# Transformer block: two FFNs around merged softmax attention and gated linear attention

A Trainium2 kernel in Tile, and a series of changes to it. Each change is traced through the code, then its result is given.

The kernel runs a first FFN over three token chunks, a mixing stage of softmax attention and a chunked gated recurrence, a merge, and a second FFN. Weights are staged in `st`, split into high and low `w` tiles, and multiplied in three matmuls per term that accumulate in PSUM. Attention works through 32 units, interleaving `prob_T`, `att_v`, the next unit's `softmax` and filler projections. The recurrence computes decay products in `prep`, builds masked score blocks `ST` in `mix`, and sums its matmuls in `head_out`. Tracked reads and writes give the waits between engines, and rotating slots and PSUM banks bound how far work runs ahead.

## The inputs

The reference program's inputs, by name, type and shape:

~~~text
x: float32 [1, 1024, 1024]
c: float32 [1, 1024]
ctx: float32 [1, 256, 1024]
c_ctx: float32 [1024]
w_mod: float32 [1, 1024, 9216]
b_mod: float32 [1, 9216]
norm_pre: float32 [1, 3, 1024]
norm_post: float32 [1, 3, 1024]
ffn_w_gate: float32 [1, 2, 1024, 2816]
ffn_w_up: float32 [1, 2, 1024, 2816]
ffn_w_down: float32 [1, 2, 2816, 1024]
w_in: float32 [1, 1024, 5376]
q_norm: float32 [1, 64]
k_norm: float32 [1, 64]
hg_lower_bound: float32 [2, 2, 512]
hg_norm: float32 [1, 128]
w_att_out: float32 [1, 512, 1024]
w_hg_out: float32 [1, 512, 1024]
w_o: float32 [1, 1024, 1024]
~~~

## The kernel

This version passes the check below. Parts that the changes do not touch are left out, as marked.

~~~python
from contextlib import ExitStack
import concourse.bass as bass
import concourse.tile as tile
from concourse import mybir
from concourse.masks import make_identity
from concourse._compat import with_exitstack
F32 = mybir.dt.float32
R = mybir.dt.float32r
U8 = mybir.dt.uint8
I32 = mybir.dt.int32
BF16 = mybir.dt.bfloat16
AF = mybir.ActivationFunctionType
ALU = mybir.AluOpType
AX = mybir.AxisListType
PSUM = bass.MemoryType.PSUM
DRAM = bass.MemoryType.DRAM
P = 128
D = 1024
KT = D // P
SEQ = 1024
NCTX = 256
T = SEQ + NCTX
DFF = 2816
NF = DFF // P
EPS = 1e-6
RSQRT_SEED = float(0x5F3759DF)
CHUNK = 64
NQH = 8
NKV = 2
HD = 64
NKT = T // P
KV_W = 128
HG_SCALE = 128 ** -0.5
ATT_SCALE = HD ** -0.5
HGH = 4
TOK_COLS = ((0, 256), (256, 512), (512, 768), (1280, 1536), (1536, 1792))
COL_COLS = ((768, 1280), (1792, 5376))
B_HQ, B_FF, B_FB, B_G, B_GA, B_GB = 0, 4, 8, 12, 16, 24
CH = ((0, 512), (512, 512), (1024, 256))
LAST = ((1, 256, 256),)
TAIL = 256
FULL = tuple((i, 0, n) for i, (_, n) in enumerate(CH))
def f32(ap):
    return ap.bitcast(F32)
@with_exitstack
def hybrid_block(ctx: ExitStack, tc: tile.TileContext, xT, cc, cols, w_mod, w_gate, w_up, w_down, w_tok, w_col,
# ... lines 47 to 49 left out
    const = ctx.enter_context(tc.tile_pool(name="const", bufs=1))
    up = ctx.enter_context(tc.tile_pool(name="u", bufs=1))
    stp = ctx.enter_context(tc.tile_pool(name="stage", bufs=3))
    dram = ctx.enter_context(tc.tile_pool(name="dram", bufs=1, space=DRAM))
    uc_ctx = ExitStack()
    ucp = uc_ctx.enter_context(tc.tile_pool(name="uc", bufs=1, side="right"))
    ident = const.tile([P, P], F32, name="ident")
    make_identity(nc, ident)
    ident_r = const.tile([P, P], R, name="ident_r")
    dve.tensor_copy(ident_r, ident)
    ones = const.tile([P, P], F32, name="ones")
    dve.memset(ones, 1.0)
    x1T = dram.tile([D, T], F32, name="x1T")
    x2T = dram.tile([D, SEQ], F32, name="x2T")
    q_d = dram.tile([SEQ, 512], F32, name="q_d")
    oatt_d = dram.tile([512, SEQ], F32, name="oatt_d")
    ohg_d = dram.tile([512, SEQ], F32, name="ohg_d")
    hq_d = dram.tile([512, SEQ], F32, name="hq_d")
    hg_d = dram.tile([512, SEQ], F32, name="hg_d")
    hv_d = dram.tile([T, 512], F32, name="hv_d")
    f_d = [dram.tile([512, T], F32, name=f"f{i}_d") for i in range(2)]
    gate_d = [dram.tile([D, SEQ], F32, name=f"gate{i}_d") for i in range(2)]
    uh = [(up if i < 2 else ucp).tile([P, KT, n], R, name=f"uh{i}") for i, (_, n) in enumerate(CH)]
    ul = [(up if i < 2 else ucp).tile([P, KT, n], R, name=f"ul{i}") for i, (_, n) in enumerate(CH)]
    def load_w(wp, src, a, eng=dve):
        st = stp.tile([P, 1024], F32, name="st")
        sp.dma_start(out=st, in_=src)
        hi = wp.tile([P, 1024], R, name="w")
        lo = wp.tile([P, 1024], R, name="w")
        act.copy(hi, st)
        eng.tensor_tensor(lo, st, f32(hi), op=ALU.subtract)
        return (hi.rearrange("p (a b) -> p a b", a=a), lo.rearrange("p (a b) -> p a b", a=a))
    def rows_p(ap):
        return ap.rearrange("(a p) b -> p a b", p=P)
    def term(ps, t, first, last):
        lh, ll, rh, rl = t
        pe.matmul(ps, lh, rh, start=first, stop=False)
        pe.matmul(ps, lh, rl, start=False, stop=False)
        pe.matmul(ps, ll, rh, start=False, stop=last)
    def mm3(ps, terms):
        for i, t in enumerate(terms):
            term(ps, t, i == 0, i == len(terms) - 1)
    def evac(k, dst, src):
        if k % 2:
            dve.tensor_copy(dst, src)
        else:
            act.copy(dst, src)
    col = const.tile([P, 137], F32, name="col")
# ... lines 98 to 100 left out
    lb = const.tile([P, 2, HGH], F32, name="lb")
    oml = const.tile([P, 2, HGH], F32, name="oml")
    le = const.tile([P, 2, 2, HGH], F32, name="le")
    mods = const.tile([P, 9, KT, 2], F32, name="mods")
    gpre = const.tile([P, 3, KT, 2], F32, name="gpre")
    gpost = const.tile([P, 3, KT, 2], F32, name="gpost")
# ... lines 107 to 117 left out
    def finish_mod(m, ds, ss):
        i, kind = divmod(m, 3)
        shape = [P, ds.stop - ds.start, ss.stop - ss.start]
        def wide(v):
            return v[:, ds].unsqueeze(2).broadcast_to(shape)
# ... lines 123 to 126 left out
        elif kind == 2:
            dve.scalar_tensor_tensor(gpost[:, i, ds, ss], md, 1.0 if i == 1 else 0.5, wide(npost[:, i]),
                                     op0=ALU.mult, op1=ALU.mult)
    def dot(st, junk, row, out):
        dve.scalar_tensor_tensor(junk, st, 1.0, row, op0=ALU.mult, op1=ALU.mult, accum_out=out)
    def mod_first(d, s, st, split=False):
        for m in (1, 0):
            t = st()
# ... lines 135 to 142 left out
    def mod_stream(ms, junkp):
        halves = []
        def step(m, d):
            ss = range(2 if m < 5 else 1)
            st = stp.tile([P, D], F32, name="st")
            sp.dma_start(out=st, in_=w_mod[m * KT + d])
            if d == 0:
                halves[:] = [const.tile([P, 2, KT], F32, name="mh", bufs=2)]
            for e in range(2):
                for s in ss:
                    part = st[:, e * 512:(e + 1) * 512]
                    to = halves[0][:, s, d:d + 1] if e else mods[:, m, d, s:s + 1]
                    dot(part, part if s == ss[-1] else junkp(), crow[s][:, e * 512:(e + 1) * 512], to)
            if d == KT - 1:
                for s in ss:
                    dve.tensor_tensor(mods[:, m, :, s], mods[:, m, :, s], halves[0][:, s], op=ALU.add)
                finish_mod(m, slice(0, KT), slice(0, len(ss)))
        return [(lambda m=m, d=d: step(m, d)) for m in ms for d in range(KT)]
    def rsqrt(r, src, width):
        w = const.tile([P, 32], F32, name="nw", bufs=4)
# ... lines 163 to 171 left out
    class Norms:
        def __init__(self, tp, psp, nacc=2, nsq=2, nxt=3, ndg=2, dgw=256, dg='dg'):
            self.dg = dg
            self.tp, self.psp, self.bufs, self.dgw = tp, psp, dict(acc=nacc, sq=nsq, xt=nxt, dg=ndg), dgw
            self.todo = []
        def tile(self, name, n):
            return self.tp.tile([P, self.dgw if name == "dg" else 512], F32, name=name, bufs=self.bufs[name])[:, 0:n]
        def bank(self):
            return self.psp.tile([P, 512], F32, name="cb")
        def columns(self, accs, n, width):
            nt = n // P
            ps = self.bank()
            for g in range(nt):
                for j, acc in enumerate(accs):
                    pe.matmul(ps[:, g:g + 1], acc[:, g * P:(g + 1) * P], ones[:, 0:1], start=(j == 0),
                              stop=(j == len(accs) - 1))
            r = const.tile([P, 4], F32, name="rc", bufs=4)[:, 0:nt]
            rsqrt(r, ps[:, 0:nt], width)
            return r
        def diag(self, accs, n, width):
            r = self.columns(accs, n, width)
            dg = self.tile(self.dg, n)
            for g in range(n // P):
                dve.tensor_scalar(dg[:, g * P:(g + 1) * P], ident, r[:, g:g + 1], None, op0=ALU.mult)
            return dg
        def spread(self, dg, n):
            ps = self.bank()[:, 0:n]
            for g in range(n // P):
                pe.matmul(ps[:, g * P:(g + 1) * P], ones, dg[:, g * P:(g + 1) * P], start=True, stop=True)
            return ps
        def squares(self, y, c0, n, j, acc):
            yj = y[:, 2 * j:2 * j + 2, c0:c0 + n]
            sq = (acc if j == 0 else self.tile("sq", 2 * n)).rearrange("p (a b) -> p a b", a=2)
            act.activation(sq, yj, AF.Square)
            if j:
                a3 = acc.rearrange("p (a b) -> p a b", a=2)
                dve.tensor_tensor(a3, a3, sq, op=ALU.add)
        def chain(self, sub, y, post, src, dst, pre):
# ... lines 210 to 213 left out
            def halves(acc):
                return [acc[:, 0:n], acc[:, n:2 * n]]
            acc = self.tile("acc", 2 * n)
# ... lines 217 to 222 left out
            acc = self.tile("acc", 2 * n) if pre is not None else None
            for j in range(nj):
                xt = self.tile("xt", 2 * n).rearrange("p (a b) -> p a b", a=2)
# ... lines 226 to 234 left out
            if pre is not None:
# ... lines 236 to 240 left out
                for j in range(nj):
# ... lines 242 to 248 left out
                    pool.tensor_tensor(ul[i][:, 2 * j:2 * j + 2, c0:c0 + n], yj, f32(hj), op=ALU.subtract)
        def add(self, *args, **kw):
            g = self.chain(*args, **kw)
            self.todo.append([g, next(g), args[0][0]])
        def pump(self):
            for it in list(self.todo):
                it[1] -= 1
                if it[1] < 0:
                    try:
                        it[1] = next(it[0])
                    except StopIteration:
                        self.todo.remove(it)
        def drain(self, chunks=(0, 1, 2)):
            while any(it[2] in chunks for it in self.todo):
                self.pump()
    def ffn(which, chunks, heads, ends, ys, wp, hp, psA, psB, finish, start, pump, tasks=(), before=lambda sub: None):
# ... lines 265 to 267 left out
        def work():
            slots[1] += 1
            while slots[0] - len(tasks) < min(slots[0], slots[0] * slots[1] / slots[2]):
                tasks.pop(0)()
        def gu(ws, sub, k_outer=False, pump=None):
            i, c0, n = sub
            cs_ = slice(c0, c0 + n)
            acc = [[psA.tile([P, 512], F32, name="bank")[:, 0:n] for _ in range(2)] for _ in ws]
            if k_outer:
# ... lines 277 to 279 left out
            for j, e, k in order:
                w = ws[j][e]
                term(acc[j][e], (w[0][:, k, :], w[1][:, k, :], uh[i][:, k, cs_], ul[i][:, k, cs_]), k == 0, k == KT - 1)
                if k_outer:
                    if j == len(ws) - 1 and e == 1:
                        pump()
                elif k == KT - 1 and pump:
                    for _ in range(n // 256):
                        pump()
            hs = []
            for pg, pu in acc:
                sl = hp.tile([P, 512], F32, name="sl", bufs=2)[:, 0:n]
                hh, hl = [hp.tile([P, 512], R, name="h")[:, 0:n] if i < 2 else hp.tile([P, 256], R, name="hc", bufs=4)
# ... lines 293 to 300 left out
        def down(ws, hs, sub, d, first, urgent=False):
            i, c0, n = sub
            py = psB.tile([P, 512], F32, name="y")[:, 0:n]
            mm3(py, [(w[0][:, d, :], w[1][:, d, :], h[0], h[1]) for w, h in zip(ws, hs)])
            yd = ys[i][:, d, c0:c0 + n]
            with tc.high_priority(None if urgent else 0):
                if first:
                    act.copy(yd, py)
                else:
                    dve.tensor_tensor(yd, py, yd, op=ALU.add)
        def gcol(wsrc, f, eng=dve):
            return load_w(wp, wsrc[which, f], KT, eng)
        def row(f):
            return load_w(wp, w_down[which, f], KT)
        def block(b, todo):
            fs = (2 * b, 2 * b + 1)
            hs = {sub[0]: [] for sub in todo}
            for f in fs:
                w = (gcol(w_gate, f), gcol(w_up, f))
                for sub in todo:
                    hs[sub[0]] += gu([w], sub, pump=pump)
                    work()
            ws = [row(f) for f in fs]
            for d in range(0, KT, 2):
                for sub in todo:
                    for e in range(2):
                        down(ws, hs[sub[0]], sub, d + e, b == 0)
                for _ in range(2):
                    pump()
                    work()
        def block_by_chunk(b, todo):
            fs = (2 * b, 2 * b + 1)
            eng = pool if b == 0 and which == 0 else dve
            gw = [(gcol(w_gate, f, eng), gcol(w_up, f, eng if f == fs[0] else dve)) for f in fs]
            ws = []
            for j, sub in enumerate(todo):
                if b == 0 and j == 0:
                    start(sub[0])
                if b == nblk - 1:
                    before(sub)
                hs = gu(gw, sub, k_outer=(b == 0), pump=pump)
                ws = ws or [row(f) for f in fs]
                if b == 0 and j + 1 < len(todo):
                    start(todo[j + 1][0])
                for d in range(KT):
                    down(ws, hs, sub, d, b == 0, b == nblk - 1)
                    if d % 4 == 3:
                        for _ in range(sub[2] // 256):
                            pump()
                if b:
                    for j in range(0, sub[2], 256):
                        finish((sub[0], sub[1] + j, 256))
# ... lines 353 to 363 left out
    w1 = w1_ctx.enter_context(tc.tile_pool(name="w1", bufs=10))
    np_ = n1_ctx.enter_context(tc.tile_pool(name="ffn1n", bufs=1, side="right"))
    psN = n1_ctx.enter_context(tc.tile_pool(name="ps1c", bufs=2, space=PSUM, side="right"))
    nrm = Norms(np_, psN, dg='sq')
    ys = [None] * 3
    for i, cm in ((1, n1_ctx), (0, y1_ctx), (2, y1_ctx)):
        yp = cm.enter_context(tc.tile_pool(name=f"ffn1y{i}", bufs=1, side="right"))
        ys[i] = yp.tile([P, KT, CH[i][1]], F32, name=f"y{i}")
    with f1_ctx:
        hp = f1_ctx.enter_context(tc.tile_pool(name="ffn1", bufs=8))
        psA = f1_ctx.enter_context(tc.tile_pool(name="ps1a", bufs=4, space=PSUM))
        psB = f1_ctx.enter_context(tc.tile_pool(name="ps1y", bufs=2, space=PSUM))
        def sl(n):
            return hp.tile([P, 512], F32, name="sl", bufs=2)[:, 0:n]
        crow = [hp.tile([P, D], F32, name=f"crow{s}", bufs=1) for s in range(2)]
        rows = {}
        def fetch(i):
            o, n = CH[i]
            for j in range(KT // 2):
                sp.dma_start(out=ys[i][:, 2 * j:2 * j + 2, :], in_=rows_p(xT[2 * j * P:(2 * j + 2) * P, o:o + n]))
        def row_norms(i):
            n = CH[i][1]
            acc = nrm.tile("acc", n)
            for d in range(KT):
                sq = acc if d == 0 else nrm.tile("sq", n)
# ... lines 389 to 392 left out
            rows[i] = nrm.tile("acc", n)
            act.copy(rows[i], ps)
        def build_u(i, before):
            o, n = CH[i]
            s = 1 if i == 2 else 0
            for d in range(KT):
                before(d)
                u32 = nrm.tile("xt", n) if i in (2,) else sl(n)
                h = uh[i][:, d, :]
                pool.tensor_tensor(u32, ys[i][:, d, :], rows[i], op=ALU.mult)
                act.activation(u32, u32, AF.Identity, bias=mods[:, 0, d, s:s + 1], scale=gpre[:, 0, d, s:s + 1])
                act.copy(h, u32)
                pool.tensor_tensor(ul[i][:, d, :], u32, f32(h), op=ALU.subtract)
        spare = ys[2].rearrange("p a b -> p (a b)").rearrange("p (t d) -> p t d", d=D)
        turn = [0]
        def stage():
            return stp.tile([P, D], F32, name="st")
        def next_spare():
            turn[0] += 1
            return spare[:, turn[0] % 2] if turn[0] % 3 else stage()
# ... lines 413 to 416 left out
                def before(d):
                    mod_first(d, 0, next_spare)
                    if d == 4:
                        fetch(1)
                    if d == 7:
                        row_norms(1)
# ... lines 423 to 427 left out
                def before(d):
                    if d == 4:
                        row_norms(2)
                    mod_first(d, 1, stage)
# ... lines 432 to 434 left out
        sp.dma_start(out=crow[0], in_=cc[0:1].partition_broadcast(P))
        sp.dma_start(out=col, in_=cols)
        act.activation(crow[0], crow[0], AF.Silu)
        fetch(0)
        def finish1(sub):
            nrm.add(sub, ys[sub[0]], 0, xT, x1T, 1)
        tasks = mod_stream((2, 3, 4, 5, 6, 7, 8), lambda: nrm.tile("sq", 512))
        ffn(0, FULL, ((1, FULL[0:2]), (1, FULL[2:3])),
# ... lines 443 to 445 left out
    y1_ctx.close()
    def tok_cols(wp, j, eng=dve):
        return [load_w(wp, w_tok[j, e], 4, eng) for e in range(2)]
    def proj_tok(ps, ws, i, t):
        a = ws[0][0].shape[1]
        ts = slice(t * P, (t + 1) * P)
        mm3(ps, [(uh[i][:, k, ts], ul[i][:, k, ts], ws[k // a][0][:, k % a, :], ws[k // a][1][:, k % a, :])
                 for k in range(KT)])
    def proj_T(ps, w, i):
        mm3(ps, [(w[0][:, k, :], w[1][:, k, :], uh[i][:, k, :], ul[i][:, k, :]) for k in range(KT)])
    class Fillers:
        def __init__(self, wp, ep, psF, eng=dve, alt=True):
            self.alt = alt
            self.eng, self.loads, self.loaded = eng, [], 0
            self.wp, self.ep, self.psF, self.todo, self.done, self.total = wp, ep, psF, [], 0, 0
        def bank(self):
            return self.psF.tile([P, 512], F32, name="fb")
        def stage(self):
            return self.ep.tile([P, 512], F32, name="ft", bufs=2)
        def cols(self, blk, j, dst, chunks):
            box = []
            def load():
                box.append(load_w(self.wp, w_col[blk + j], KT, self.eng))
            def one(i):
                o, n = CH[i]
                ps = self.bank()[:, 0:n]
                proj_T(ps, box[0], i)
                t = self.stage()[:, 0:n]
                with tc.high_priority():
                    evac(i if self.alt else 0, t, ps)
                sp.dma_start(out=dst[j * P:(j + 1) * P, o:o + n], in_=t)
            self.add(load, [(lambda i=i: one(i)) for i in chunks])
        def hv(self, c0):
            box = []
            def load():
                box.append(tok_cols(self.wp, 3 + c0 // 256, self.eng))
            def one(i, t):
                ps = self.bank()[:, 0:256]
                proj_tok(ps, box[0], i, t)
                s = self.stage()[:, 0:256]
                with tc.high_priority():
                    evac(t, s, ps)
                o = CH[i][0] + t * P
                sp.dma_start(out=hv_d[o:o + P, c0:c0 + 256], in_=s)
            self.add(load, [(lambda i=i, t=t: one(i, t)) for i in range(3) for t in range(CH[i][1] // P)])
        def add(self, load, items):
            g = len(self.loads)
            self.loads.append(load)
            self.todo += [(g, it) for it in items]
        def prefetch(self, g):
            while self.loaded <= min(g, len(self.loads) - 1):
                self.loads[self.loaded]()
                self.loaded += 1
        def next(self):
            g, it = self.todo.pop(0)
            self.prefetch(g + 1)
            it()
        def upto(self, frac):
            self.total = max(self.total, len(self.todo) + self.done)
            while self.todo and self.done < self.total * frac:
                self.done += 1
                self.next()
    def head_rms(tp, v, nh, gain, cs, out):
        w = 2 * nh * HD
        sq = tp.tile([P, 512], F32, name="sq", bufs=2)[:, 0:w]
        sq4 = sq.rearrange("p (t h d) -> p t h d", t=2, d=HD)
        act.activation(sq4, v, AF.Square)
        ss = const.tile([P, 16], F32, name="ssh", bufs=4)[:, 0:2 * nh]
# ... lines 514 to 520 left out
        n = tp.tile([P, 512], F32, name="nn", bufs=2)[:, 0:w]
# ... lines 522 to 533 left out
    with tc.tile_pool(name="mix", bufs=1, reuse_waits="tile") as mp, \
            tc.tile_pool(name="ps2a", bufs=2, space=PSUM, reuse_waits="tile") as psA, ExitStack() as att_ctx:
        qk_ctx = ExitStack()
        psQ = qk_ctx.enter_context(tc.tile_pool(name="psQ", bufs=4, space=PSUM, reuse_waits="tile"))
        qp = qk_ctx.enter_context(tc.tile_pool(name="qk", bufs=1, reuse_waits="tile"))
        def bank(dt=F32):
            return psA.tile([P, 512], dt, name="bank")
        rt = stp.tile([P, 1024], F32, name="st").rearrange("p (s t d) -> p s t d", s=2, t=8)
        gains = qp.tile([P, 2, HD], F32, name="gains")
        gcs = [qp.tile([P, 1024], F32, name=f"gcs{i}").rearrange("p (s t d) -> p s t d", s=2, t=8) for i in range(2)]
        kT = [mp.tile([P, T], R, name=f"kT{g}") for g in range(NKV)]
        vv = mp.tile([P, NKT, NKV, 2, HD], R, name="vv")
# ... lines 546 to 558 left out
        def rope(s, i, ti):
            return (gcs[s][:, 0, ti:ti + 2], gcs[s][:, 1, ti:ti + 2]) if i < 2 else None
        def pair(ws, i, t):
            ps = psQ.tile([P, 512], F32, name="qb")
            for e in range(2):
                proj_tok(ps[:, e * 256:(e + 1) * 256], ws, i, t + e)
            return ps.rearrange("p (t h d) -> p t h d", t=2, d=HD)
        def kv_pair(i, t):
            ti = CH[i][0] // P + t
            ps = pair(wkv, i, t)
            k32 = qp.tile([P, 2, NKV, HD], F32, name="k32", bufs=2)
            head_rms(qp, ps[:, :, 0:NKV], NKV, gains[:, 1], rope(1, i, ti), k32)
            khl = qp.tile([P, 2, NKV, 2, HD], R, name="khl", bufs=2)
# ... lines 572 to 585 left out
        def q_pair(i, t, half):
            ti = CH[i][0] // P + t
            ps = pair(wq[half], i, t)
            q32 = qp.tile([P, 2, 256], F32, name="q32", bufs=2)
            head_rms(qp, ps, NQH // 2, gains[:, 0], rope(0, i, ti), q32.rearrange("p t (h d) -> p t h d", d=HD))
            sp.dma_start(out=rows_p(q_d[ti * P:(ti + 2) * P, half * 256:(half + 1) * 256]), in_=q32)
            for _ in range(2):
                nrm.pump()
# ... lines 594 to 601 left out
        psF = att_ctx.enter_context(tc.tile_pool(name="ps2f", bufs=2, space=PSUM, side="right", reuse_waits="tile"))
# ... lines 603 to 624 left out
        ap_ = att_ctx.enter_context(tc.tile_pool(name="att", bufs=1, reuse_waits="tile"))
        psO = att_ctx.enter_context(tc.tile_pool(name="ps2o", bufs=1, space=PSUM, reuse_waits="tile"))
        psS = att_ctx.enter_context(tc.tile_pool(name="psS", bufs=1, space=PSUM, reuse_waits="tile"))
        units = [(qb, h) for qb in range(4) for h in range(NQH)]
        qsrc = {}
        def load_q(n):
            qb, h = units[n]
            if h == 0:
                q32 = stp.tile([P, 1024], F32, name="st").rearrange("p (t d) -> p t d", t=2)
                sp.dma_start(out=q32, in_=q_d[qb * 256:(qb + 1) * 256, :].rearrange("(t p) d -> p t d", p=P))
                qsrc[qb] = q32
            qd = ap_.tile([P, 2, 2, 2, HD], R, name="qd", bufs=2)
# ... lines 637 to 644 left out
            qT = ap_.tile([P, 512], R, name="qT", bufs=2)
            act.copy(qT, f32(pt))
            return qT
        def softmax(n, qT, t):
            g = units[n][1] // (NQH // NKV)
            S = psS.tile([P, 1536], F32, name="S")[:, 0:T]
            for c0 in range(0, T, 512):
                cs_ = slice(c0, min(c0 + 512, T))
                for s in range(2):
                    pe.matmul(S[:, cs_], qT[:, (s * 2 + t) * P:(s * 2 + t + 1) * P], kT[g][:, cs_],
                              start=(s == 0), stop=(s == 1))
            m = const.tile([P, 4], F32, name="mx", bufs=4)[:, 0:4]
            dve.reduce_max(m[:, 0:1], S, axis=AX.X)
            dve.tensor_scalar(m[:, 1:2], m[:, 0:1], -ATT_SCALE, None, op0=ALU.mult)
            pr = ap_.tile([P, T], F32, name="pr", bufs=4)
            act.activation(pr, S, AF.Exp, bias=m[:, 1:2], scale=ATT_SCALE, accum_out=m[:, 2:3])
            dve.reciprocal(m[:, 3:4], m[:, 2:3])
            act.activation(pr, pr, AF.Copy, scale=m[:, 3:4])
            return pr
        def prob_T(prob, kp):
            pt = bank()
            for a in range(2):
                kt = 2 * kp + a
                for t in range(2):
                    pe.transpose(pt[:, (a * 2 + t) * P:(a * 2 + t + 1) * P], prob[t][:, kt * P:(kt + 1) * P], ident)
            ph = ap_.tile([P, 2, 256], R, name="ph", bufs=3)
            pl = ap_.tile([P, 2, 256], R, name="pl", bufs=3)
            act.copy(ph.rearrange("p a q -> p (a q)"), pt)
            dve.tensor_tensor(pl.rearrange("p a q -> p (a q)"), pt, f32(ph).rearrange("p a q -> p (a q)"),
                              op=ALU.subtract)
            return ph, pl
        def att_v(n, po, kp, pp):
            g = units[n][1] // (NQH // NKV)
            for a in range(2):
                kt = 2 * kp + a
                v2 = vv[:, kt, g].rearrange("p s d -> p (s d)")
                pe.matmul(po, v2, pp[0][:, a], start=(kt == 0), stop=False)
                pe.matmul(po, v2, pp[1][:, a], start=False, stop=(kt == NKT - 1))
        qT = load_q(0)
        prob = [softmax(0, qT, t) for t in range(2)]
        for n, (qb, h) in enumerate(units):
            more = n + 1 < len(units)
            nxt = []
            if more:
                qT = load_q(n + 1)
                nxt.append(softmax(n + 1, qT, 0))
            po = psO.tile([P, 256], F32, name="po")
            pend = []
            for kp in range(NKT // 2):
                pend.append(prob_T(prob, kp))
                if kp > 1:
                    att_v(n, po, kp - 2, pend[kp - 2])
                if kp == 2:
                    fl.upto((2 * n + 1) / (2 * len(units)))
                if kp == 3 and more:
                    nxt.append(softmax(n + 1, qT, 1))
            fl.upto((2 * n + 2) / (2 * len(units)))
            for kp in range(NKT // 2 - 2, NKT // 2):
                att_v(n, po, kp, pend[kp])
            ob = ap_.tile([P, 256], F32, name="ob", bufs=2)[0:HD]
            act.copy(ob, po[HD:P, :])
            dve.tensor_tensor(ob, po[0:HD, :], ob, op=ALU.add)
            sp.dma_start(out=oatt_d[h * HD:(h + 1) * HD, qb * 256:(qb + 1) * 256], in_=ob)
            prob = nxt
# ... lines 709 to 712 left out
    wp = out_ctx.enter_context(tc.tile_pool(name="hgw", bufs=4, reuse_waits="tile"))
    ep = out_ctx.enter_context(tc.tile_pool(name="hge", bufs=1, reuse_waits="tile"))
    psF = out_ctx.enter_context(tc.tile_pool(name="ps3f", bufs=2, space=PSUM, reuse_waits="tile"))
    with tc.tile_pool(name="hg", bufs=1, reuse_waits="tile") as hp, \
            tc.tile_pool(name="psH", bufs=6, space=PSUM, reuse_waits="tile") as psH:
        fl = Fillers(wp, ep, psF, pool, False)
        for j in range(KT):
            fl.cols(B_GA, j, gate_d[0], (0, 1))
            fl.cols(B_GB, j, gate_d[1], (0, 1))
        calls = [0]
        def fill():
            calls[0] += 1
            fl.upto(calls[0] / 64)
        lower_bounds(hp.tile([P, 16], F32, name="lbr"))
        m01 = hp.tile([P, T + 1], BF16, name="m01")
        pool.memset(m01, 1.0)
        pool.memset(m01[:, 0::CHUNK], 0.0)
        masks = [hp.tile([P, 512], U8, name=f"mask{i}") for i in range(2)]
        mst = stp.tile([P, 1024], F32, name="st")
        sp.dma_start(out=mst[:, 0:512], in_=mask_f)
        sp.dma_start(out=mst[:, 512:1024], in_=mask_b)
        for i in range(2):
            dve.tensor_copy(masks[i], mst[:, i * 512:(i + 1) * 512])
        ST = [hp.tile([P, 8, P], F32, name=f"ST{i}") for i in range(2)]
        for i in range(2):
            pool.memset(ST[i], 0.0)
        def hbank():
            return psH.tile([P, 512], F32, name="hb")
        def w4(name, bufs=2):
            return hp.tile([P, SEQ], F32, name=name, bufs=bufs)
        def table(*args, **kw):
            tc.stamp_issue_order_token(act.activation(*args, **kw).ins, "tables")
        def load_head(h):
            rows = slice(h * P, (h + 1) * P)
            fs = []
            for d in range(2):
                t = hp.tile([P, T], F32, name="fs", bufs=3)
                sp.dma_start(out=t, in_=f_d[d][rows, :])
                fs.append(t)
            q = hp.tile([P, SEQ], F32, name="q", bufs=1)
            g = hp.tile([P, SEQ], F32, name="g", bufs=2)
            vt = hp.tile([P, NKT, P], F32, name="vt", bufs=2)
            sp.dma_start(out=q, in_=hq_d[rows, :])
            sp.dma_start(out=vt, in_=hv_d[:, rows].rearrange("(b p) d -> p b d", p=P))
            sp.dma_start(out=g, in_=hg_d[rows, :])
            table(fs[0], fs[0], AF.Sigmoid)
            sq = w4("sg", 1)
            table(sq, q, AF.Sigmoid)
            table(fs[1], fs[1], AF.Sigmoid)
            sg = w4("sg", 1)
            table(sg, g, AF.Sigmoid)
            tc.stamp_issue_order_token(act.preload_act_table_set("natural_log_exp_and_others").ins, "tables")
            dve.scalar_tensor_tensor(q, q, HG_SCALE, sq, op0=ALU.mult, op1=ALU.mult)
            pool.tensor_tensor(g, g, sg, op=ALU.mult)
            return fs, q, g, vt
        def prep(h, d, fs, q):
            act.activation(fs, fs, AF.Identity, scale=oml[:, d, h:h + 1], bias=lb[:, d, h:h + 1])
            k = hp.tile([P, T], F32, name="k", bufs=2)
            pool.tensor_scalar(k, fs, -1.0, 1.0, op0=ALU.mult, op1=ALU.add)
            table(fs, fs, AF.Ln)
            b = hp.tile([P, T], F32, name="b", bufs=2)
            if d == 0:
                dve.tensor_tensor_scan(b, m01[:, 0:T], fs, 0.0, op0=ALU.mult, op1=ALU.add)
            else:
                dve.tensor_tensor_scan(b[:, ::-1], m01[:, 1:T + 1][:, ::-1], fs[:, ::-1], 0.0,
                                       op0=ALU.mult, op1=ALU.add)
            mid, last = (31, 63) if d == 0 else (32, 0)
            b3 = b.rearrange("p (c t) -> p c t", t=CHUNK)
            x3 = b3[:, 0:16]
            fx = fs[:, 0:SEQ]
            dve.tensor_tensor(fx.rearrange("p (c t) -> p c t", t=CHUNK), x3,
                              x3[:, :, mid:mid + 1].broadcast_to([P, 16, CHUNK]), op=ALU.subtract)
            f, s_ = (0, 1) if d == 0 else (1, 0)
            dec = hp.tile([P, 52], F32, name="dec", bufs=2)
            em, el = dec[:, 20:36], dec[:, 36:52]
            dve.tensor_copy(dec[:, 0:20], b3[:, :, last])
            dve.tensor_copy(em, x3[:, :, mid])
            dve.tensor_tensor(el, dec[:, 0:16], em, op=ALU.subtract)
            bc = b3[:, 16:20]
            dve.tensor_tensor(bc, bc, dec[:, 16:20].unsqueeze(2).broadcast_to([P, 4, CHUNK]), op=ALU.subtract)
            act.activation(dec, dec, AF.Exp)
            qt = w4("qt")
            act.activation(qt, fx, AF.Exp)
            act.activation(fx, fx, AF.Exp, scale=-1.0)
            bx = b[:, SEQ:T]
            act.activation(bx, bx, AF.Exp, scale=-1.0)
            dec2 = hp.tile([P, 10], F32, name="dec2", bufs=2)
            dve.tensor_tensor(dec2, dec[:, 0:20:2], dec[:, 1:20:2], op=ALU.mult)
            dve.tensor_tensor(qt, qt, q, op=ALU.mult)
            dve.tensor_tensor(fx, fx, k[:, 0:SEQ], op=ALU.mult)
            dve.tensor_tensor(bx, bx, k[:, SEQ:T], op=ALU.mult)
            bf = bc[:, f::2]
            dve.tensor_tensor(bf, bf, dec[:, 16 + s_:20:2].unsqueeze(2).broadcast_to([P, 2, CHUNK]), op=ALU.mult)
            def wide(v, n):
                return v.unsqueeze(2).broadcast_to([P, n, CHUNK])
            k3, t3 = (t.rearrange("p (c t) -> p c t", t=CHUNK) for t in (fx, qt))
            q2 = hp.tile([P, 512], F32, name="q2", bufs=2)
            k1 = hp.tile([P, 512], F32, name="k1", bufs=2)
            dve.tensor_tensor(k1.rearrange("p (c t) -> p c t", t=CHUNK), k3[:, f::2], wide(el[:, f::2], 8), op=ALU.mult)
            dve.tensor_tensor(q2.rearrange("p (c t) -> p c t", t=CHUNK), t3[:, s_::2], wide(em[:, s_::2], 8),
                              op=ALU.mult)
            dve.tensor_tensor(el[:, f::2], el[:, f::2], dec[:, s_:16:2], op=ALU.mult)
            dve.tensor_tensor(em[:, s_::2], em[:, s_::2], dec[:, f:16:2], op=ALU.mult)
            dve.tensor_tensor(x3, k3, wide(el, 16), op=ALU.mult)
            qb = w4("qb", 3)
            dve.tensor_tensor(qb.rearrange("p (c t) -> p c t", t=CHUNK), t3, wide(em, 16), op=ALU.mult)
            return fx, qt, qb, b, q2, k1, dec2
        def mix(d, vt, fx, qt, qb, b, q2, k1, dec2):
            f, s_ = (0, 1) if d == 0 else (1, 0)
            ps = hbank()
            kr = slice(f * CHUNK, (f + 1) * CHUNK)
            for i in range(8):
                c_ = slice(i * CHUNK, (i + 1) * CHUNK)
                pe.matmul(ps[kr, c_], k1[:, c_], q2[:, c_], start=True, stop=True)
            act.copy(ST[d][kr, :, s_ * CHUNK:(s_ + 1) * CHUNK], ps[kr].rearrange("p (b t) -> p b t", t=CHUNK))
            ps = hbank()
            H = CHUNK // 2
            parts = ((f * H, 0, CHUNK), (s_ * H, s_ * H, H))
            for i in range(16):
                row, col = (i % 2) * CHUNK, (i // 2) * CHUNK
                for r0, t0, tn in parts:
                    c0 = i * CHUNK
                    pe.matmul(ps[row + r0:row + r0 + H, col + t0:col + t0 + tn], fx[:, c0 + r0:c0 + r0 + H],
                              qt[:, c0 + t0:c0 + t0 + tn], start=True, stop=True, tile_position=(0, row + r0))
            p3 = ps.rearrange("p (b t) -> p b t", t=CHUNK)
            m3 = masks[d].rearrange("p (b t) -> p b t", t=CHUNK)
            for j in range(2):
                for r0, t0, tn in parts:
                    rs = slice(j * CHUNK + r0, j * CHUNK + r0 + H)
                    dve.copy_predicated(ST[d][rs, :, j * CHUNK + t0:j * CHUNK + t0 + tn], m3[rs, :, t0:t0 + tn],
                                        p3[rs, :, t0:t0 + tn])
# ... lines 844 to 846 left out
            Sp = hp.tile([P, 8, P], F32, name="Sp", bufs=2)
            state = []
            def to_tokens(blks):
                ps = hbank()
                for i, bk in enumerate(blks):
                    pe.transpose(ps[:, i * P:(i + 1) * P], b[:, bk * P:(bk + 1) * P], ident)
                n = len(blks) * P
                kt = hp.tile([P, 512], F32, name="kt", bufs=2)
                act.copy(kt[:, 0:n], ps[:, 0:n])
                return kt
            def update(blks, kt):
                ps = hbank()
                for i, bk in enumerate(blks):
                    pe.matmul(ps[:, i * P:(i + 1) * P], kt[:, i * P:(i + 1) * P], vt[:, bk, :], start=True, stop=True)
                for i, bk in enumerate(blks):
                    ds = ps[:, i * P:(i + 1) * P]
                    if not state:
                        nxt = hp.tile([P, P], F32, name="s0", bufs=2)
                        dve.tensor_copy(nxt, ds)
                    else:
                        nxt = Sp[:, order[len(state) + 1], :]
                        dve.scalar_tensor_tensor(nxt, state[-1], dec2[:, bk:bk + 1], ds, op0=ALU.mult, op1=ALU.add)
                    state.append(nxt)
            kts = [to_tokens(groups[0])]
# ... lines 871 to 877 left out
        def head_out(h, vt, g, dirs):
            rows = slice(h * P, (h + 1) * P)
            both = hp.tile([P, 8, P], F32, name="both")
            pool.tensor_tensor(both, ST[0], ST[1], op=ALU.add)
            ss = hp.tile([P, 8], F32, name="ss", bufs=2)
            pss = []
            for half in range(2):
                ps = hbank()
                for i in range(4):
                    bk = half * 4 + i
                    o = ps[:, i * P:(i + 1) * P]
                    pe.matmul(o, both[:, bk, :], vt[:, bk, :], start=True, stop=False)
                    for d, (qb, Sp) in enumerate(dirs):
                        pe.matmul(o, qb[:, bk * P:(bk + 1) * P], Sp[:, bk, :], start=False, stop=(d == 1))
                sq = hp.tile([P, 512], F32, name="sq", bufs=2)
                act.activation(sq, ps, AF.Square)
                dve.reduce_sum(ss[:, half * 4:half * 4 + 4], sq.rearrange("p (b e) -> p b e", e=P), axis=AX.X)
                pss.append((ps, sq))
            fill()
            r = hp.tile([P, 8], F32, name="rr", bufs=2)
            rsqrt(r, ss, P)
            for half, (ps, on) in enumerate(pss):
                dve.tensor_tensor(on.rearrange("p (b e) -> p b e", e=P), ps.rearrange("p (b e) -> p b e", e=P),
                                  r[:, half * 4:half * 4 + 4].unsqueeze(2).broadcast_to([P, 4, P]), op=ALU.mult)
            fill()
            for half, (_, on) in enumerate(pss):
                cs_ = slice(half * 512, half * 512 + 512)
                ps = hbank()
                for i in range(4):
                    pe.transpose(ps[:, i * P:(i + 1) * P], on[:, i * P:(i + 1) * P], ident)
                og = g[:, cs_]
                dve.scalar_tensor_tensor(og, ps, col[:, 120:121], og, op0=ALU.mult, op1=ALU.mult)
                sp.dma_start(out=ohg_d[rows, cs_], in_=og)
        for _ in range(4):
# ... lines 912 to 914 left out
        for h in range(HGH):
            fs, q, g, vt = heads[h]
            nxt = prep(h, 1, fs[1], q)
            dirs = [mix(0, vt, *ready)]
            if h + 1 < HGH:
                heads.append(load_head(h + 1))
                ready = prep(h + 1, 0, heads[h + 1][0][0], heads[h + 1][1])
            dirs.append(mix(1, vt, *nxt))
            head_out(h, vt, g, dirs)
    w2_ctx = ExitStack()
    wp = w2_ctx.enter_context(tc.tile_pool(name="ffn2w", bufs=12, side="right", reuse_waits="tile"))
    with tc.tile_pool(name="mrg", bufs=1, reuse_waits="tile") as mp, \
            tc.tile_pool(name="ps4m", bufs=4, space=PSUM, reuse_waits="tile") as psM:
        src = [[None, None], [None, None]]
        fl.upto(1)
        for b, dsrc in enumerate((oatt_d, ohg_d)):
            for i in range(2):
                o, n = CH[i]
                hi = mp.tile([P, 4, 512], R, name=f"h{b}{i}")
                lo = mp.tile([P, 4, 512], R, name=f"l{b}{i}")
                for k2 in range(2):
                    st = stp.tile([P, 1024], F32, name="st").rearrange("p (a b) -> p a b", a=2)
# ... lines 937 to 941 left out
        for d in range(KT):
            cs_ = slice(d * P, (d + 1) * P)
            wh, wl = load_w(wp, w_mrg[d], KT)
            for i in range(2):
                o, n = CH[i]
                gts = []
                for b in range(2):
                    hi, lo = src[i][b]
                    ps = psM.tile([P, 512], F32, name="bank")
                    mm3(ps, [(wh[:, 4 * b + k, :], wl[:, 4 * b + k, :], hi[:, k, :], lo[:, k, :])
                             for k in range(4)])
                    gt = mp.tile([P, 512], F32, name="gt", bufs=5)
# ... lines 954 to 962 left out
    with tc.tile_pool(name="ffn2y", bufs=1, reuse_waits="tile") as yp, \
            tc.tile_pool(name="ps4a", bufs=4, space=PSUM, reuse_waits="tile") as psA, \
            tc.tile_pool(name="ps4y", bufs=2, space=PSUM, reuse_waits="tile") as psB, \
            tc.tile_pool(name="ps4c", bufs=2, space=PSUM, reuse_waits="tile") as psC:
        ys = [yp.tile([P, KT, 512], F32, name=f"y{i}") for i in range(2)]
        def bank():
            return psA.tile([P, 512], F32, name="bank")
        with tc.tile_pool(name="ffn2", bufs=10, reuse_waits="tile") as hp, w2_ctx:
# ... lines 971 to 982 left out
            def keep_residual(sub):
                if sub != (0, 0, 512):
                    return
                for i, c0, n in LAST:
                    o = CH[i][0] + c0
                    tr = [bank() for _ in range(4)]
                    for q in range(2):
                        st = stp.tile([P, 1024], F32, name="st").rearrange("p (a b) -> p a b", a=4)
# ... lines 991 to 994 left out
                    kept[c0] = [hp.tile([P, 512], F32, name="xk", bufs=4) for _ in range(4)]
                    for k in range(4):
                        evac(k, kept[c0][k], tr[k])
            def close_out(sub):
# ... lines 999 to 1001 left out
                acc = nrm.tile("acc", 2 * n)
# ... lines 1003 to 1016 left out
            def finish2(sub):
                if sub in LAST:
                    close_out(sub)
                else:
                    nrm.add(sub, ys[sub[0]], 2, x2T, out_t, None)
# ... lines 1022 to 1024 left out
def consts():
# ... lines 1026 to 1028 left out
    col = np.tile(np.arange(64, dtype=np.float32), 16)[:, None] * inv
# ... lines 1030 to 1038 left out
    def lines(*vs):
        return np.concatenate([v.reshape(-1, P) for v in vs]).T
    def cols(w, n=P):
        k, m = w.shape
        return w.reshape(k // P, P, m // n, n).transpose(2, 1, 0, 3)
# ... lines 1044 to 1062 left out
def kernel(**inputs):
# ... lines 1064 to 1068 left out
    args = [nc.dram_tensor(k, a.shape, mybir.dt.from_np(a.dtype), kind="ExternalInput").ap()
            for k, a in arrays.items()]
    out_t = nc.dram_tensor("out_0", (D, SEQ - TAIL), F32, kind="ExternalOutput").ap()
    out_e = nc.dram_tensor("out_1", (TAIL, D), F32, kind="ExternalOutput").ap()
# ... lines 1073 to 1078 left out
~~~

## The check

Each version is built for the chip and then run in the instruction-level simulator with its race detector on. The run must end, and the outputs must be finite and agree with the reference within bounds. A version can fail by a data race (a PSUM bank conflict among them), a semaphore race, a deadlock, NaN or inf, wrong values, a read of memory that it has not written, or a refusal by the build. The simulator fills memory that was never written with NaN and refuses most reads of bytes that still belong to an earlier tile. Tile gives a tile its slot at its first write; tiles of one tag take their slots in the order in which the code first writes them, while other ready work may be reordered; a deadlock over slots is found when the kernel is built.

## Change 1, to the kernel above

~~~diff
--- before.py
+++ after.py
@@ -308,8 +308,8 @@
                     act.copy(yd, py)
                 else:
                     dve.tensor_tensor(yd, py, yd, op=ALU.add)
-        def gcol(wsrc, f, eng=dve):
-            return load_w(wp, wsrc[which, f], KT, eng)
+        def gcol(wsrc, f):
+            return load_w(wp, wsrc[which, f], KT)
         def row(f):
             return load_w(wp, w_down[which, f], KT)
         def block(b, todo):
@@ -330,8 +330,7 @@
                     work()
         def block_by_chunk(b, todo):
             fs = (2 * b, 2 * b + 1)
-            eng = pool if b == 0 and which == 0 else dve
-            gw = [(gcol(w_gate, f, eng), gcol(w_up, f, eng if f == fs[0] else dve)) for f in fs]
+            gw = [(gcol(w_gate, f), gcol(w_up, f)) for f in fs]
             ws = []
             for j, sub in enumerate(todo):
                 if b == 0 and j == 0:
@@ -439,7 +438,7 @@
         def finish1(sub):
             nrm.add(sub, ys[sub[0]], 0, xT, x1T, 1)
         tasks = mod_stream((2, 3, 4, 5, 6, 7, 8), lambda: nrm.tile("sq", 512))
-        ffn(0, FULL, ((1, FULL[0:2]), (1, FULL[2:3])),
+        ffn(0, FULL, ((1, FULL),),
             ((((2, 0, 256), (0, 0, 512)),) * 2, (((1, 0, 512),), ((1, 0, 256), (1, 256, 256)))),
             ys, w1, hp, psA, psB, finish1, start1, nrm.pump, tasks)
     nrm.drain((0, 2))
@@ -768,7 +767,7 @@
         def prep(h, d, fs, q):
             act.activation(fs, fs, AF.Identity, scale=oml[:, d, h:h + 1], bias=lb[:, d, h:h + 1])
             k = hp.tile([P, T], F32, name="k", bufs=2)
-            pool.tensor_scalar(k, fs, -1.0, 1.0, op0=ALU.mult, op1=ALU.add)
+            dve.tensor_scalar(k, fs, -1.0, 1.0, op0=ALU.mult, op1=ALU.add)
             table(fs, fs, AF.Ln)
             b = hp.tile([P, T], F32, name="b", bufs=2)
             if d == 0:
~~~

The change moves the weight-split subtractions of `gcol` and the `k` computation in `prep` to the vector engine, and runs the first FFN's opening block over all three chunks as one head. Two things are to be checked: whether the ten `w` slots of `w1` can serve that head's eight `gcol` and four `row` tiles without a circular wait, and whether `k` reads `fs` before `Ln` overwrites it.

`w1` has `bufs=10`. At `b == 0` the four `gcol` calls write eight `w` tiles, and the two `row` calls after the first `gu` write four. The first `row` takes slots nine and ten. The second waits for two `gcol` tiles, which the third chunk's `gu` reads last. That `gu` needs no `row` weight: its four `psA` banks come from the preceding `gu`, chunks 0 and 1 take four `h` tiles each of eight, and chunk 2 takes four `hc` of four. The waiting `row` pins one of three `st` slots, leaving two for staging. All three `gu` can run ahead of `down`, so the wait never closes on itself.

In `prep`, act's `Identity` writes `fs`, `dve.tensor_scalar` reads it into `k`, and `table(fs, fs, AF.Ln)` rewrites it. These are tracked accesses on two engines: the vector read waits for `Identity`, and `Ln` waits for that read. `k` has two slots, and its last readers, the `fx` and `bx` products, stand in the same `prep`, so a slot's previous user is finished by earlier code.

Verdict: it passes the check.

Result: the version passed the check.

## Change 2, on top of change 1

~~~diff
--- before.py
+++ after.py
@@ -693,9 +693,9 @@
                 pend.append(prob_T(prob, kp))
                 if kp > 1:
                     att_v(n, po, kp - 2, pend[kp - 2])
-                if kp == 2:
+                if kp == 1:
                     fl.upto((2 * n + 1) / (2 * len(units)))
-                if kp == 3 and more:
+                if kp == 2 and more:
                     nxt.append(softmax(n + 1, qT, 1))
             fl.upto((2 * n + 2) / (2 * len(units)))
             for kp in range(NKT // 2 - 2, NKT // 2):
@@ -767,7 +767,7 @@
         def prep(h, d, fs, q):
             act.activation(fs, fs, AF.Identity, scale=oml[:, d, h:h + 1], bias=lb[:, d, h:h + 1])
             k = hp.tile([P, T], F32, name="k", bufs=2)
-            dve.tensor_scalar(k, fs, -1.0, 1.0, op0=ALU.mult, op1=ALU.add)
+            pool.tensor_scalar(k, fs, -1.0, 1.0, op0=ALU.mult, op1=ALU.add)
             table(fs, fs, AF.Ln)
             b = hp.tile([P, T], F32, name="b", bufs=2)
             if d == 0:
@@ -797,7 +797,7 @@
             act.activation(bx, bx, AF.Exp, scale=-1.0)
             dec2 = hp.tile([P, 10], F32, name="dec2", bufs=2)
             dve.tensor_tensor(dec2, dec[:, 0:20:2], dec[:, 1:20:2], op=ALU.mult)
-            dve.tensor_tensor(qt, qt, q, op=ALU.mult)
+            pool.tensor_tensor(qt, qt, q, op=ALU.mult)
             dve.tensor_tensor(fx, fx, k[:, 0:SEQ], op=ALU.mult)
             dve.tensor_tensor(bx, bx, k[:, SEQ:T], op=ALU.mult)
             bf = bc[:, f::2]
@@ -825,21 +825,14 @@
                 pe.matmul(ps[kr, c_], k1[:, c_], q2[:, c_], start=True, stop=True)
             act.copy(ST[d][kr, :, s_ * CHUNK:(s_ + 1) * CHUNK], ps[kr].rearrange("p (b t) -> p b t", t=CHUNK))
             ps = hbank()
-            H = CHUNK // 2
-            parts = ((f * H, 0, CHUNK), (s_ * H, s_ * H, H))
             for i in range(16):
-                row, col = (i % 2) * CHUNK, (i // 2) * CHUNK
-                for r0, t0, tn in parts:
-                    c0 = i * CHUNK
-                    pe.matmul(ps[row + r0:row + r0 + H, col + t0:col + t0 + tn], fx[:, c0 + r0:c0 + r0 + H],
-                              qt[:, c0 + t0:c0 + t0 + tn], start=True, stop=True, tile_position=(0, row + r0))
-            p3 = ps.rearrange("p (b t) -> p b t", t=CHUNK)
-            m3 = masks[d].rearrange("p (b t) -> p b t", t=CHUNK)
+                rs = slice((i % 2) * CHUNK, (i % 2 + 1) * CHUNK)
+                c_ = slice(i * CHUNK, (i + 1) * CHUNK)
+                pe.matmul(ps[rs, (i // 2) * CHUNK:(i // 2 + 1) * CHUNK], fx[:, c_], qt[:, c_], start=True, stop=True)
             for j in range(2):
-                for r0, t0, tn in parts:
-                    rs = slice(j * CHUNK + r0, j * CHUNK + r0 + H)
-                    dve.copy_predicated(ST[d][rs, :, j * CHUNK + t0:j * CHUNK + t0 + tn], m3[rs, :, t0:t0 + tn],
-                                        p3[rs, :, t0:t0 + tn])
+                rs = slice(j * CHUNK, (j + 1) * CHUNK)
+                dve.copy_predicated(ST[d][rs, :, rs], masks[d][rs].rearrange("p (b t) -> p b t", t=CHUNK),
+                                    ps[rs].rearrange("p (b t) -> p b t", t=CHUNK))
             fill()
             order = [8, 9] + list(range(8)) if d == 0 else [9, 8] + list(range(7, -1, -1))
             groups = [order[0:4], order[4:8], order[8:9]]
~~~

The change issues attention's fillers and second `softmax` a step earlier, moves `k` and the `qt` product to `pool`, and makes `mix` compute and copy whole 64-by-64 blocks. Two things are to be checked: whether `masks` keeps every unwanted element of the full `ps` blocks out of `ST`, and whether the `S`, `pr`, `ph` and `pl` slots can be released in the new attention order.

For `d == 0`, `prep` refers each 64-token chunk to `mid` 31: `qt` carries exp(b_t − b_31) and `fx` carries exp(b_31 − b_s). `b` accumulates `Ln` of the gates and falls along the chunk. The version it starts from skips keys 32 to 63 against queries 0 to 31; in every product it keeps, at least one decay factor is at most one. `pe.matmul(ps[rs, ...], fx[:, c_], qt[:, c_], ...)` now computes that quadrant, where neither factor is below one. At s = 63, t = 0 the exponents are 32 and 31 decays, 63 together. fp32 overflows above 88.7, which a mean decay of 1.41, a gate near 0.244, passes before `q` and `k` scale the factors: each factor can be finite while the product is inf.

`masks` governs only what is written to `ST`. The inf is already in the `hbank()` tile, and `copy_predicated` takes all of `ps[rs]`, 64 by 512, as input. Even if no unselected element reaches `ST`, the check rejects the inf at that read.

The attention slots do hold: four `pr` cover two units, `Exp` frees `S`, and `att_v` at `kp - 2` frees `ph` and `pl`.

Verdict: it produces NaN or inf.

Result: the version produced NaN or inf.

~~~text
NonfiniteError: hb_14565 has 28 nonfinite elements, 0.08544921875%
~~~

## Change 3, on top of change 1

~~~diff
--- before.py
+++ after.py
@@ -438,7 +438,7 @@
         def finish1(sub):
             nrm.add(sub, ys[sub[0]], 0, xT, x1T, 1)
         tasks = mod_stream((2, 3, 4, 5, 6, 7, 8), lambda: nrm.tile("sq", 512))
-        ffn(0, FULL, ((1, FULL),),
+        ffn(0, FULL, ((1, FULL[0:2]), (1, FULL[2:3])),
             ((((2, 0, 256), (0, 0, 512)),) * 2, (((1, 0, 512),), ((1, 0, 256), (1, 256, 256)))),
             ys, w1, hp, psA, psB, finish1, start1, nrm.pump, tasks)
     nrm.drain((0, 2))
@@ -825,21 +825,14 @@
                 pe.matmul(ps[kr, c_], k1[:, c_], q2[:, c_], start=True, stop=True)
             act.copy(ST[d][kr, :, s_ * CHUNK:(s_ + 1) * CHUNK], ps[kr].rearrange("p (b t) -> p b t", t=CHUNK))
             ps = hbank()
-            H = CHUNK // 2
-            parts = ((f * H, 0, CHUNK), (s_ * H, s_ * H, H))
             for i in range(16):
-                row, col = (i % 2) * CHUNK, (i // 2) * CHUNK
-                for r0, t0, tn in parts:
-                    c0 = i * CHUNK
-                    pe.matmul(ps[row + r0:row + r0 + H, col + t0:col + t0 + tn], fx[:, c0 + r0:c0 + r0 + H],
-                              qt[:, c0 + t0:c0 + t0 + tn], start=True, stop=True, tile_position=(0, row + r0))
-            p3 = ps.rearrange("p (b t) -> p b t", t=CHUNK)
-            m3 = masks[d].rearrange("p (b t) -> p b t", t=CHUNK)
+                rs = slice((i % 2) * CHUNK, (i % 2 + 1) * CHUNK)
+                c_ = slice(i * CHUNK, (i + 1) * CHUNK)
+                pe.matmul(ps[rs, (i // 2) * CHUNK:(i // 2 + 1) * CHUNK], fx[:, c_], qt[:, c_], start=True, stop=True)
             for j in range(2):
-                for r0, t0, tn in parts:
-                    rs = slice(j * CHUNK + r0, j * CHUNK + r0 + H)
-                    dve.copy_predicated(ST[d][rs, :, j * CHUNK + t0:j * CHUNK + t0 + tn], m3[rs, :, t0:t0 + tn],
-                                        p3[rs, :, t0:t0 + tn])
+                rs = slice(j * CHUNK, (j + 1) * CHUNK)
+                dve.copy_predicated(ST[d][rs, :, rs], masks[d][rs].rearrange("p (b t) -> p b t", t=CHUNK),
+                                    ps[rs].rearrange("p (b t) -> p b t", t=CHUNK))
             fill()
             order = [8, 9] + list(range(8)) if d == 0 else [9, 8] + list(range(7, -1, -1))
             groups = [order[0:4], order[4:8], order[8:9]]
@@ -877,7 +870,7 @@
         def head_out(h, vt, g, dirs):
             rows = slice(h * P, (h + 1) * P)
             both = hp.tile([P, 8, P], F32, name="both")
-            pool.tensor_tensor(both, ST[0], ST[1], op=ALU.add)
+            dve.tensor_tensor(both, ST[0], ST[1], op=ALU.add)
             ss = hp.tile([P, 8], F32, name="ss", bufs=2)
             pss = []
             for half in range(2):
~~~

The change splits the first FFN's opening head back into two chunk groups, makes `mix` compute and copy whole 64-by-64 blocks, and moves the `both` add to the vector engine. Two things are to be checked: whether the ten `w` slots of `w1` can serve both groups' weight tiles without a circular wait, and whether `masks` keeps every unwanted element of the full `ps` blocks out of `ST`.

Each group loads eight `gcol` and four `row` tiles into ten `w` slots. In the first, the second `row` waits for two `gcol` tiles, freed by chunk 1's `gu`, which needs four `psA` banks and the second four of eight `h` tiles but no `down`. The second group's `gcol` tiles take slots that `gu` and `down` of chunks 0 and 1 release, and its `row` tiles follow chunk 2's `gu`, which fills four `hc`. No circle forms.

In `mix` the matmul now covers all 64 keys by 64 queries. `prep` gives `fx` the factor exp(b_mid − b_s) and `qt` exp(b_t − b_mid). With `mid` 31 and falling `b`, keys 32 to 63 and queries 0 to 30 make both exponents positive: up to 32 plus 31 decays. A mean decay of 1.41 per token, a gate near 0.244, gives 88.8, past fp32's 88.7. Scaled by `q` and `k`, two finite factors can thus put inf in the `hbank()` tile.

`masks` selects writes into `ST`, but `copy_predicated` reads the whole `ps[rs]`. Whatever `masks` keeps out of `ST`, the check rejects the inf at that read, ahead of the `both` add.

Verdict: it produces NaN or inf.

Result: the version produced NaN or inf.

~~~text
NonfiniteError: hb_14601 has 28 nonfinite elements, 0.08544921875%
~~~
